# A change to a kernel

A Trainium2 kernel in Tile. Each change is traced through the code before it is run; then its result is given, and at the end why.

## The inputs

From the reference program:

~~~python
D_MODEL = 1024
BATCH = 1
SEQ = 1024
DEPTH = 2
N_EVEN = (DEPTH + 1) // 2
N_ODD = DEPTH // 2
SSD_HEADS = 16
SSD_HEAD_DIM = 64
SSD_INNER = SSD_HEADS * SSD_HEAD_DIM
SSD_GROUPS = 4
SSD_STATE = 128
SSD_CONV = 4
SSD_CONV_PAD = (2, 1)
SSD_CHUNK = 128
SSD_XBC = SSD_INNER + 2 * SSD_GROUPS * SSD_STATE
SC_WIDTH = 1024
SC_CONV = 3
MLA_HEADS = 8
MLA_Q_RANK = 256
MLA_KV_RANK = 128
MLA_NOPE = 64
MLA_ROPE = 32
MLA_V = 64
MLA_WIDTH = MLA_HEADS * MLA_V
ROPE_THETA = 10000.0
ATTN_BLOCK = 128
ATTN_SCALE = (MLA_NOPE + MLA_ROPE) ** -0.5
POOL_WINDOWS = (2, 4, 8, 16)
POOL_GROUP = 128
POOL_WIDTH = POOL_GROUP * len(POOL_WINDOWS)
EPS = 1e-5
ALPHA = (2 * DEPTH) ** 0.25
BETA = (8 * DEPTH) ** -0.25
EVEN_SIZES = (SSD_INNER, SSD_XBC, 2 * SSD_HEADS, SC_WIDTH, SC_WIDTH, SC_WIDTH, SC_WIDTH)
ODD_SIZES = (MLA_Q_RANK, MLA_KV_RANK, MLA_ROPE, MLA_WIDTH, POOL_WIDTH, POOL_WIDTH)
EVEN_PROJ = sum(EVEN_SIZES)
ODD_PROJ = sum(ODD_SIZES)
EVEN_OUT = SSD_INNER + SC_WIDTH
~~~

The reference program's inputs, by name, type and shape:

~~~text
x: float32 [1, 1024, 1024]
positions: int32 [1, 1024]
ev_w_in: float32 [1, 1024, 7200]
ev_conv_w: float32 [1, 4, 2048]
ev_conv_b: float32 [1, 2048]
ev_a_log: float32 [1, 2, 16]
ev_dt_bias: float32 [1, 2, 16]
ev_d_skip: float32 [1, 2, 16]
ev_norm_g: float32 [1, 1024]
ev_sc_conv_w: float32 [1, 3, 1024]
ev_w_out: float32 [1, 2048, 1024]
ev_ln_g: float32 [1, 1024]
ev_ln_b: float32 [1, 1024]
od_w_in: float32 [1, 1024, 1952]
od_q_norm_g: float32 [1, 256]
od_w_uq: float32 [1, 256, 768]
od_kv_norm_g: float32 [1, 128]
od_w_ukv: float32 [1, 128, 1024]
od_pool_w: float32 [1, 4, 128, 128]
od_pool_scale: float32 [1, 512]
od_w_out: float32 [1, 1024, 1024]
od_ln_g: float32 [1, 1024]
od_ln_b: float32 [1, 1024]
~~~

## The kernel

This version passes the check below. Parts that the changes do not touch are left out, as marked.

~~~python
from contextlib import ExitStack
import numpy as np
import concourse.bass as bass
import concourse.tile as tile
from concourse import mybir
from concourse._compat import with_exitstack
F32 = mybir.dt.float32
F32R = mybir.dt.float32r
I32 = mybir.dt.int32
AF = mybir.ActivationFunctionType
ALU = mybir.AluOpType
AX = mybir.AxisListType
PSUM = bass.MemoryType.PSUM
DRAM = bass.MemoryType.DRAM
P = 128
S = 1024
D = 1024
KD = D // P
HALF = 512
NB = S // P
G = 4
# ... lines 22 to 27 left out
NEG = np.float32(-1e30)
def col_range(key):
    kd = key[0]
    if kd == "X":
        return 1024 + 128 * key[1]
    if kd == "B":
        return 2048 + 128 * key[1]
    if kd == "C":
        return 2560 + 128 * key[1]
    if kd == "br":
        return 3104 + 1024 * key[1] + 128 * key[2]
    raise KeyError(key)
def wtile(inputs, key):
    kd = key[0]
    w0 = np.asarray(inputs["ev_w_in"])[0]
    if kd == "Z":
        t = w0[512 * key[2]:512 * key[2] + 512, 256 * key[1]:256 * key[1] + 256]
        return t.reshape(4, P, 256).transpose(1, 0, 2).reshape(P, 1024)
    if kd == "O":
        return np.asarray(inputs["ev_w_out"])[0][128 * key[1]:128 * key[1] + 128]
    if kd == "I":
        t = np.asarray(inputs["od_w_in"])[0][:, key[1]:key[1] + 128]
    else:
        c = col_range(key)
        t = w0[:, c:c + 128]
    return t.reshape(KD, P, P).transpose(1, 0, 2).reshape(P, 1024)
# ... lines 54 to 59 left out
L1_ORDER = "t0 l2 t1 l3 t2 l4 t3 l5 m0 l6 m1 l7".split()
YB_AT = (0, 1, 2, 3, 4, 5, 6, 7)
X_AT = (10, 11, 12, 13)
WOB, WOI, WOG, PI, NV, LA = 2, 3, 1, 1, 0, 2
T4B, T2B, CVB, RAWB, E2B = 1, 6, 3, 3, 4
def main_plan():
    ops = []
    queue = []
    def tile_steps(key):
        return [("fm", key, kk) for kk in range(KD)]
    def to_front(keys):
        n = 0
        while n < len(queue) and queue[n][2] != 0:
            n += 1
        queue[n:n] = [s for key in keys for s in tile_steps(key)]
    def pull(n):
        for _ in range(min(n, len(queue))):
# ... lines 77 to 83 stand in the diff
        for q in BR_ORDER:
            queue += tile_steps(("br", q, j))
    for g in range(G):
        ops.append(("z0", g))
# ... lines 88 to 94 stand in the diff
            if i > 0:
                ops.append(("p2s", g, C2[i - 1]))
        ops.append(("p2s", g, C2[-1]))
        ops.append(("p2b", g))
        if g + 1 < G:
            to_front([("X", 2 * g + 2), ("X", 2 * g + 3), ("B", g + 1), ("C", g + 1)])
        ops.append(("p3f", g, C3[0]))
        pull(FC)
        for i, c in enumerate(C3):
            if i + 1 < NB:
                ops.append(("p3f", g, C3[i + 1]))
            if g == G - 1 and i == 2:
                ops.append(("tp", 0))
            if g == G - 1 and i == NB - 1:
                ops.append(("tp", 1))
            pull(F3)
            ops.append(("p3b", g, c))
        while any(s[1][0] in ("B", "C", "X") for s in queue):
            pull(1)
    ops.append(("end",))
    ops.append(("tp", 2))
    pull(4)
    ops.append(("tp", 3))
    pull(4)
    ops += [("sw", 0, i) for i in range(SW_N)]
    pull(len(queue))
    ops.append(("sw", 1, 0))
    for n in range(NP):
        for i in range(7):
            ops.append(("sp", n, i))
            if n + 1 < NP and 0 < i + 1 < SW_N:
                ops.append(("sw", n + 1, i + 1))
        if n + 2 < NP:
            ops.append(("sw", n + 2, 0))
        if n in YA_P:
            ops.append(("ya", YA_P.index(n)))
    for c in range(len(YA_P), NB):
        ops.append(("ya", c))
    return ops
SW_N = 6
YA_P = (1, 2)
PAIRS = [p for j in range(J0, 8) for p in ((("br", 1, j), ("br", 2, j)), (("br", 3, j), ("br", 0, j)))]
NP = len(PAIRS)
ODD_ORDER = [c for j in range(4) for c in (928 + 128 * j, 1440 + 128 * j)] + [416 + 128 * j for j in range(4)]
# ... lines 139 to 145 stand in the diff
    seq += [("O", kk) for h in range(2) for kk in range(2 * KD)]
    seq += [("I", c) for c in ODD_ORDER]
# ... lines 148 to 157 stand in the diff
    w = f("ev_w_in")[0]
    w1 = f("od_w_in")[0]
    tiles = [wtile(inputs, key) for key in weight_index()]
    vec = np.zeros((P, V_N), x.dtype)
    cw = f("ev_conv_w")[0]
    vec[:, V_CONVW:V_CONVW + 64] = cw.reshape(4, 16, P).transpose(2, 1, 0).reshape(P, 64)
    vec[:, V_CONVB:V_CONVB + 16] = f("ev_conv_b")[0].reshape(16, P).T
    vec[:, V_SCW:V_SCW + 24] = f("ev_sc_conv_w")[0].reshape(3, 8, P).transpose(2, 1, 0).reshape(P, 24)
    vec[:, V_NG:V_NG + 8] = f("ev_norm_g")[0].reshape(8, P).T
# ... lines 167 to 173 stand in the diff
    consts = np.concatenate([ident, up, up.T, NEG * (1 - up), NEG * (1 - up.T)], axis=1)
    inv = np.zeros((4, 16), np.float32)
    for gi, win in enumerate(POOL_W):
        for e in range(16):
            pos = e if e < 8 else S - 16 + e
            lo, hi = max(pos - win // 2, 0), min(pos + win - win // 2, S)
            inv[gi, e] = np.float32(1.0) / np.float32(hi - lo)
    wukv = f("od_w_ukv")[0].reshape(P, 8, 128)
    return {
        "x": c(x.reshape(NB, P, D)),
        "xT": c(x.reshape(2, HALF, KD, P).transpose(0, 3, 2, 1)),
        "pos": c(f("positions")[0].reshape(NB, P).T),
        "wt": c(np.stack(tiles)),
        "wdt": c(w[:, 3072:3104].reshape(KD, P, 32).transpose(1, 0, 2)),
        "vec": vec,
# ... lines 189 to 194 stand in the diff
        "w1t": c(w1[:, :416].reshape(KD, P, 416).transpose(1, 0, 2)),
        "wuq": c(f("od_w_uq")[0].reshape(2, P, 768).transpose(1, 0, 2)),
        "wuk": c(wukv[:, :, :64].reshape(P, 512)),
        "wuv": c(wukv[:, :, 64:].reshape(P, 512)),
        "pw": c(f("od_pool_w")[0].transpose(1, 0, 2)),
        "wo1": c(f("od_w_out")[0].reshape(KD, P, 1024).transpose(1, 0, 2)),
    }
INV_FREQ = np.array([np.float32(10000.0) ** np.float32(-i / 16.0) for i in range(16)], np.float32)
def fl(ap):
    return ap.rearrange("p a b -> p (a b)")
def bc_last(ap, n):
    s = list(ap.shape)
    return ap.unsqueeze(len(s)).broadcast_to(s + [n])
def bc_mid(ap, axis, n):
    s = list(ap.shape)
    return ap.unsqueeze(axis).broadcast_to(s[:axis] + [n] + s[axis:])
class Weights:
    def __init__(self, k, pool, ahead=1):
        self.k, self.pool, self.ahead = k, pool, ahead
        self.seq, self.idx = weight_seq(), weight_index()
        self.limit = self.seq.index(("O", 0))
        self.loaded = self.done = self.used = 0
        self.raw, self.out = {}, {}
    def load(self, upto):
        while self.loaded < min(upto, self.limit):
            i = self.loaded
            raw = self.pool.tile([P, 1024], F32, name="wraw", tag="wraw", bufs=RAWB)
            self.last = self.k.nc.sync.dma_start(out=raw, in_=self.k.a["wt"][self.idx[self.seq[i]]]).ins
            self.raw[i] = raw
            self.loaded += 1
    def split(self, upto):
        nc = self.k.nc
        while self.done < min(upto, self.limit):
            i = self.done
            self.load(i + 1)
            raw = self.raw.pop(i)
            hi = self.pool.tile([P, 1024], F32R, name="whi", tag="whi", bufs=3)
            lo = self.pool.tile([P, 1024], F32R, name="wlo", tag="wlo", bufs=3)
            nc.scalar.copy(out=hi, in_=raw)
            nc.vector.tensor_tensor(out=lo, in0=raw, in1=hi.bitcast(F32), op=ALU.subtract)
            self.out[i] = (hi, lo)
            self.done += 1
            self.load(i + 2)
    def release(self):
        self.limit = len(self.seq)
        self.split(self.used + 1 + self.ahead)
    def get(self, key):
        i = self.used
        assert self.seq[i] == key, (self.seq[i], key)
        self.split(i + 1 + self.ahead)
        self.used += 1
        return self.out.pop(i)
class K:
    pass
def setup(k):
    nc, tc, ctx, a = k.nc, k.tc, k.ctx, k.a
    k.const = ctx.enter_context(tc.tile_pool(name="const", bufs=1))
    k.big = ctx.enter_context(tc.tile_pool(name="big", bufs=8))
    k.dram = ctx.enter_context(tc.tile_pool(name="dr", bufs=1, space=DRAM))
    cs = k.const.tile([P, 640], F32, name="consts")
    k.ident, k.up, k.lo = (cs[:, 128 * i:128 * i + 128] for i in range(3))
    k.mask = view(cs[:, 384:640], 2)
    k.vec = k.const.tile([P, V_N], F32, name="vec")
    def load_consts():
        nc.sync.dma_start(out=k.vec, in_=a["vec"])
        nc.sync.dma_start(out=cs, in_=a["consts"])
# ... lines 261 to 264 left out
    k.pa = ctx.enter_context(tc.tile_pool(name="psa", bufs=2, space=PSUM))
    k.pb = ctx.enter_context(tc.tile_pool(name="psb", bufs=4, space=PSUM))
def big(k, name):
    return k.big.tile([P, 4096], F32R, name=name, tag="big")
def view(t, n):
    return t.rearrange("p (a b) -> p a b", a=n)
def cody(v, bits):
    out, rest = [], v
    for b in bits:
        m, e = np.frexp(rest)
        q = np.round(m * 2.0 ** b) / 2.0 ** b * 2.0 ** int(e)
        out.append(float(q))
        rest -= q
    out.append(float(np.float32(rest)))
    return out
def rope_tables(k, tmp):
    nc, a = k.nc, k.a
    V = nc.vector
# ... lines 283 to 285 left out
    nc.sync.dma_start(out=posi, in_=a["pos"])
    invf = k.const.tile([P, 16], F32, name="invf")
    nc.sync.dma_start(out=invf, in_=a["invf"].partition_broadcast(P))
    posf = k.const.tile([P, NB], F32, name="posf")
    V.tensor_copy(out=posf, in_=posi)
    rest = t("ang")
    V.tensor_tensor(out=view(rest, NB), in0=bc_last(posf, 16), in1=bc_mid(invf, 1, NB), op=ALU.mult)
# ... lines 293 to 297 left out
        V.tensor_scalar(out=nn, in0=v, scalar1=float(1.0 / two_pi), scalar2=mag, op0=ALU.mult, op1=ALU.add)
        V.tensor_scalar(out=nn, in0=nn, scalar1=mag, scalar2=None, op0=ALU.subtract)
    nn = t("rnn")
    for i, sh in enumerate((18, 6, None)):
        if sh is not None:
# ... lines 303 to 308 left out
            for cc in cody(c - two_pi if c > np.pi else c, (9, 10)):
                q = t("rq")
                V.tensor_scalar(out=q, in0=top, scalar1=2.0 ** -sh, scalar2=cc, op0=ALU.mult, op1=ALU.mult)
                terms.append(q)
# ... lines 313 to 316 left out
        V.scalar_tensor_tensor(out=ph, in0=nn, scalar=-P1, in1=ph, op0=ALU.mult, op1=ALU.add)
# ... lines 318 to 329 left out
        V.scalar_tensor_tensor(out=acc, in0=nn, scalar=-pc, in1=acc, op0=ALU.mult, op1=ALU.add)
    lim = 3.1415925
    V.tensor_scalar(out=acc, in0=acc, scalar1=lim, scalar2=-lim, op0=ALU.min, op1=ALU.max)
    V.scalar_tensor_tensor(out=nn, in0=acc, scalar=-1.0, in1=acc, op0=ALU.mult, op1=ALU.max)
    V.tensor_scalar(out=nn, in0=nn, scalar1=-1.0, scalar2=float(np.float32(np.pi / 2)), op0=ALU.mult, op1=ALU.add)
    nc.scalar.activation(out=k.sin2[:, :, 16:32], in_=view(acc, NB), func=AF.Sin)
    nc.scalar.activation(out=k.cos2[:, :, 0:16], in_=view(nn, NB), func=AF.Sin)
    V.tensor_copy(out=k.cos2[:, :, 16:32], in_=k.cos2[:, :, 0:16])
    V.tensor_scalar(out=k.sin2[:, :, 0:16], in0=k.sin2[:, :, 16:32], scalar1=-1.0, scalar2=None, op0=ALU.mult)
def mm3(nc, out, shi, slo, mhi, mlo, start, stop):
    nc.tensor.matmul(out, shi, mhi, start=start, stop=False)
    nc.tensor.matmul(out, shi, mlo, start=False, stop=False)
    nc.tensor.matmul(out, slo, mhi, start=False, stop=stop)
def mm6(nc, outs, shi, slo, mhis, mlos, start, stop):
    for out, mhi, mlo in zip(outs, mhis, mlos):
        nc.tensor.matmul(out, shi, mhi, start=start, stop=False)
        nc.tensor.matmul(out, shi, mlo, start=False, stop=False)
    for out, mhi in zip(outs, mhis):
# ... lines 348 to 359 stand in the diff
    nc.sync.dma_start(out=alog, in_=a["alog"].partition_broadcast(P))
    dsk = tp.tile([P, 32], F32, name="dsk")
    nc.sync.dma_start(out=dsk, in_=a["dsk"].partition_broadcast(P))
    k.dsum = sp.tile([P, 16], F32, name="dsum")
# ... lines 364 to 377 stand in the diff
    V.reciprocal(out=s, in_=s)
    V.tensor_tensor(out=s, in0=s, in1=e, op=ALU.mult)
    V.tensor_tensor(out=s2, in0=s, in1=s, op=ALU.mult)
    V.tensor_scalar(out=p, in0=s2, scalar1=1.0 / 17.0, scalar2=None, op0=ALU.mult)
    for j in range(7, 0, -1):
        V.scalar_tensor_tensor(out=p, in0=p, scalar=1.0 / (2 * j + 1), in1=s2, op0=ALU.add, op1=ALU.mult)
    V.scalar_tensor_tensor(out=p, in0=p, scalar=1.0, in1=s, op0=ALU.add, op1=ALU.mult)
    V.tensor_scalar(out=X, in0=X, scalar1=0.0, scalar2=None, op0=ALU.max)
    dt = t("dt")
    V.scalar_tensor_tensor(out=dt, in0=p, scalar=2.0, in1=X, op0=ALU.mult, op1=ALU.add)
    da = t("da")
    V.scalar_tensor_tensor(out=view(da, NB), in0=view(dt, NB), scalar=-1.0, in1=bc_mid(aexp, 1, NB), op0=ALU.mult, op1=ALU.mult)
    ones = tp.tile([P, P], F32, name="ones")
    nc.vector.memset(ones, 1.0)
    cp = k.pb.tile([P, 512], F32, name="cps", tag="pb")
# ... lines 393 to 402 left out
    nc.scalar.copy(out=k.cs, in_=cp[:, 0:256])
# ... lines 404 to 406 left out
    V.tensor_tensor(out=dec, in0=cp[:, 256:512], in1=k.cs, op=ALU.subtract)
    nc.scalar.activation(out=dec, in_=dec, func=AF.Exp)
    V.tensor_scalar(out=dt, in0=dt, scalar1=0.25, scalar2=None, op0=ALU.mult)
    V.tensor_tensor(out=k.dw, in0=dec, in1=dt, op=ALU.mult)
    V.tensor_scalar(out=dt, in0=dt, scalar1=1e-37, scalar2=None, op0=ALU.max)
    nc.scalar.activation(out=dt, in_=dt, func=AF.Ln)
    V.tensor_tensor(out=k.eb, in0=dt, in1=k.cs, op=ALU.subtract)
    k.crow = k.dram.tile([NB, 2, 16 * P], F32, name="crow")
    rowT = big(k, "rowT").bitcast(F32)[:32, 0:NB * P].rearrange("p (c l) -> p c l", c=NB)
    for q in range(2):
        rp = k.pb.tile([P, 512], F32, name="rps", tag="pb")
        for c in range(4):
            nc.tensor.transpose(out=rp[:32, P * c:P * c + P], in_=k.cs[:, 32 * (4 * q + c):32 * (4 * q + c) + 32], identity=k.ident)
        nc.scalar.copy(out=fl(rowT[:, 4 * q:4 * q + 4]), in_=rp[:32])
    nc.sync.dma_start(out=k.crow.rearrange("c d (h l) -> (d h) c l", l=P), in_=rowT)
def split(nc, hi, lo, src, lo_eng, scale=None):
    if scale is None:
        nc.scalar.copy(out=hi, in_=src)
        lo_eng.tensor_tensor(out=lo, in0=src, in1=hi.bitcast(F32), op=ALU.subtract)
    else:
        nc.scalar.mul(out=hi, in_=src, mul=scale)
        nc.vector.scalar_tensor_tensor(out=lo, in0=src, scalar=scale, in1=hi.bitcast(F32), op0=ALU.mult, op1=ALU.subtract)
def layer0_main(k):
    nc, tc, a = k.nc, k.tc, k.a
    V, A, GP, PE = nc.vector, nc.scalar, nc.gpsimd, nc.tensor
    W = k.W
    k.x1d = k.dram.tile([NB, P, D], F32, name="x1d")
    k.yad = k.dram.tile([NB, P, D], F32, name="yad")
    k.ybd = k.dram.tile([NB, P, S], F32, name="ybd")
    bctx, sctx = ExitStack(), ExitStack()
    cvp = bctx.enter_context(tc.tile_pool(name="cvp", bufs=1))
    k.dts_pool = sctx.enter_context(tc.tile_pool(name="dts", bufs=1))
    dctx = ExitStack()
    dtp = dctx.enter_context(tc.tile_pool(name="dtt", bufs=1))
    wdt = dtp.tile([P, 256], F32, name="dtraw")
    nc.sync.dma_start(out=wdt, in_=a["wdt"].rearrange("p k f -> p (k f)"))
    xs = [[big(k, f"x{h}{q}").rearrange("p (s a t) -> p s a t", s=2, a=4) for q in range(2)] for h in range(2)]
# ... lines 444 to 480 stand in the diff
    def t4(name):
        return cvp.tile([P, S], F32, name=name, tag="t4", bufs=T4B)
    def t2(name, dt=F32):
        return tp.tile([P, 512], dt, name=name, tag="t2", bufs=T2B)
    def cv(name):
        return cvp.tile([P, 512], F32, name=name, tag="cv", bufs=CVB)
    def t1(name, dt=F32):
        return tp.tile([P, 256], dt, name=name, tag="t1", bufs=4)
    groups = [dict() for _ in range(G)]
    def conv_half(ps, idx, dst, h):
        w = lambda j: k.vec[:, V_CONVW + 4 * idx + j:V_CONVW + 4 * idx + j + 1]
        lo = HALF * h
        acc = cv("cacc")
        A.activation(out=acc, in_=ps[:, lo:lo + HALF], func=AF.Identity, bias=k.vec[:, V_CONVB + idx:V_CONVB + idx + 1], scale=w(2))
        for j, sh in ((1, -1), (0, -2), (3, 1)):
            a0 = -sh if h == 0 and sh < 0 else 0
            a1 = HALF - sh if h == 1 and sh > 0 else HALF
            V.scalar_tensor_tensor(out=acc[:, a0:a1], in0=ps[:, lo + a0 + sh:lo + a1 + sh], scalar=w(j), in1=acc[:, a0:a1], op0=ALU.mult, op1=ALU.add)
        th = cv("cth")
        A.activation(out=th, in_=acc, func=AF.Tanh, scale=0.5)
        if dst is None:
            dst = acc
        V.scalar_tensor_tensor(out=dst, in0=th, scalar=1.0, in1=acc, op0=ALU.add, op1=ALU.mult)
        return dst
    br = {}
    def br_conv(u, j):
        hs = [slice(0, HALF), slice(HALF, S)]
        w = lambda i: k.vec[:, V_SCW + 3 * j + i:V_SCW + 3 * j + i + 1]
        br["a"] = []
        for h in range(2):
            acc = cvp.tile([P, 512], F32, name="bra", tag="bra", bufs=2)
            A.mul(out=acc, in_=u[:, hs[h]], mul=w(1))
            for i, sh in ((0, -1), (2, 1)):
                a0 = 1 if h == 0 and sh < 0 else 0
                a1 = HALF - 1 if h == 1 and sh > 0 else HALF
                lo = HALF * h + sh
                V.scalar_tensor_tensor(out=acc[:, a0:a1], in0=u[:, lo + a0:lo + a1], scalar=w(i), in1=acc[:, a0:a1], op0=ALU.mult, op1=ALU.add)
            br["a"].append(acc)
    def fm_finish(key, ps):
        kd = key[0]
        if kd == "X":
            g, j = key[1] // 2, key[1] % 2
            st = groups[g]
            if j == 0 and "xfm" not in st:
                st["xfm"] = view(big(k, "xfm").bitcast(F32), 4)
            for h in range(2):
                conv_half(ps, key[1], st["xfm"][:, j, HALF * h:HALF * h + HALF], h)
        elif kd in ("B", "C"):
            g, q = key[1], "BC".index(kd)
            st = groups[g]
            if "xfm" not in st:
                st["xfm"] = view(big(k, "xfm").bitcast(F32), 4)
            for h in range(2):
                conv_half(ps, 8 + 4 * q + g, st["xfm"][:, 2 + q, HALF * h:HALF * h + HALF], h)
        else:
            q, j = key[1], key[2]
            hs = [slice(0, HALF), slice(HALF, S)]
            if q == 1:
                br["u"] = t4("bru")
                A.copy(out=br["u"], in_=ps)
# ... lines 541 to 547 left out
            else:
                for h in range(2):
                    th = cv("brt")
                    A.activation(out=th, in_=ps[:, hs[h]], func=AF.Tanh, scale=0.5)
                    V.scalar_tensor_tensor(out=th, in0=th, scalar=1.0, in1=ps[:, hs[h]], op0=ALU.add, op1=ALU.mult)
                    acc = br["a"][h]
                    GP.tensor_tensor(out=acc, in0=acc, in1=th, op=ALU.mult)
                    nc.sync.dma_start(out=k.ybd[j, :, hs[h]], in_=acc)
    live = {}
    def op_fm(key, kk):
        if kk == 0:
            live[key] = (W.get(key), k.pa.tile([P, 1024], F32, name="gps", tag="pa"))
        (whi, wlo), ps = live[key]
        wh, wl = view(whi, KD), view(wlo, KD)
        mm6(nc, halves(ps), wh[:, kk, :], wl[:, kk, :], *zip(*(xhl(h, kk) for h in range(2))), kk == 0, kk == KD - 1)
        if kk == KD - 1:
            del live[key]
# ... lines 565 to 573 stand in the diff
    def op_z(g, c):
        st = groups[g]
        h, o = c // 4, (c % 4) * P
        ps = k.pb.tile([P, 512], F32, name="zps", tag="pb")[:, 0:256]
        for kk in range(KD):
            wh, wl = st["zw"][kk // 4]
            mm3(nc, ps, *(t[:, o:o + P] for t in xhl(h, kk)), view(wh, 4)[:, kk % 4, :], view(wl, 4)[:, kk % 4, :], kk == 0, kk == KD - 1)
        zt = t1("zt")
        A.activation(out=zt, in_=ps, func=AF.Tanh, scale=0.5)
        V.scalar_tensor_tensor(out=st["zs"][:, c, :], in0=zt, scalar=1.0, in1=ps, op0=ALU.add, op1=ALU.mult)
    def s_cols(c):
        return slice(256 if c == NB - 1 else 0, 256 if c == 0 else 512)
    def h_cols(c):
        return slice(256 if c == 0 else 0, 256 if c == NB - 1 else 512)
    def dirs(cols):
        return slice(cols.start // 256, cols.stop // 256)
    def op_p2(g, c):
        st = groups[g]
        g4 = slice(4 * g, 4 * g + 4)
        hin = st["hin"]
        ps = k.pb.tile([P, 512], F32, name="xps", tag="pb")
        for j in range(3):
            PE.transpose(out=ps[:, P * j:P * j + P], in_=st["xfm"][:, j, P * c:P * c + P], identity=k.ident)
        A.copy(out=st["xtm"][:, c, :], in_=ps[:, 0:256])
        bhl = t1("bhl", F32R)
        bh, bl = bhl[:, 0:P], bhl[:, P:256]
        split(nc, bh, bl, ps[:, 256:384], V)
# ... lines 601 to 604 left out
        V.tensor_tensor(out=xd.rearrange("p (q h d) -> p q h d", q=2, h=HPG)[:, d], in0=bc_mid(xv, 1, d.stop - d.start), in1=bc_last(dw4[:, c, d, g4], HD), op=ALU.mult)
        xh, xl = t2("xdh", F32R), t2("xdl", F32R)
        split(nc, xh[:, cols], xl[:, cols], xd[:, cols], nc.gpsimd)
        st["s", c] = (bh, bl, xh[:, cols], xl[:, cols])
    def op_p2s(g, c):
        st = groups[g]
        g4 = slice(4 * g, 4 * g + 4)
        hin = st["hin"]
        bh, bl, xh, xl = st.pop(("s", c))
        sps = k.pb.tile([P, 512], F32, name="sps", tag="pb")
        mm3(nc, sps[:, s_cols(c)], bh, bl, xh, xl, True, True)
        for d in range(2):
# ... lines 617 to 623 left out
            elif c == (0, NB - 1)[d]:
                A.copy(out=dst, in_=src)
                st["seen", d].add(c)
            else:
                A.copy(out=dst, in_=src)
                st["late", d].append(c)
    def h_decay(g, c, d):
        o = 256 * d
        hm = t1("hm")
        GP.tensor_tensor(out=view(hm, HPG), in0=view(groups[g]["hin"][:, c, o:o + 256], HPG), in1=bc_last(et4[:, c, d, 4 * g:4 * g + 4], HD), op=ALU.mult)
        return hm
    def op_p2b(g):
        st = groups[g]
# ... lines 637 to 644 left out
    def op_p3f(g, c):
        st = groups[g]
        g4 = slice(4 * g, 4 * g + 4)
        blk = slice(P * c, P * c + P)
        cbp = k.pb.tile([P, 512], F32, name="cbp", tag="pb")[:, 0:P]
        PE.matmul(cbp, st["xfm"][:, 2, blk], st["xfm"][:, 3, blk], start=True, stop=True)
        E2 = tp.tile([P, 2, 512], F32, name="E2", tag="E2", bufs=E2B)
        E, tb = E2[:, 0], E2[:, 1]
        hs = slice(512 * g, 512 * g + 512)
        nc.sync.dma_start(out=E2, in_=k.crow[c:c + 1, :, hs].partition_broadcast(P))
        E4 = E2.rearrange("p d (h l) -> p d h l", h=HPG)
        V.tensor_tensor(out=E4, in0=E4, in1=bc_mid(k.mask, 2, HPG), op=ALU.add)
        for h in range(HPG):
            for d in range(2):
                A.activation(out=E4[:, d, h], in_=E4[:, d, h], func=AF.Exp, bias=eb4[:, c, d, 4 * g + h:4 * g + h + 1])
        V.tensor_tensor(out=E, in0=E, in1=tb, op=ALU.add)
        V.tensor_tensor(out=view(E, HPG), in0=view(E, HPG), in1=bc_mid(cbp, 1, HPG), op=ALU.mult)
        st["f", c] = E
    def op_p3b(g, c):
        st = groups[g]
        M = st.pop(("f", c))
        g4 = slice(4 * g, 4 * g + 4)
        blk = slice(P * c, P * c + P)
        xt = st["xtm"][:, c, :]
        yo = k.pb.tile([P, 512], F32, name="yo", tag="pb")
        cols = h_cols(c)
        d = dirs(cols)
        PE.matmul(yo[:, cols], st["xfm"][:, 3, blk], st["hin"][:, c, cols], start=True, stop=True)
        to = t2("to")
        tov, yov = (t.rearrange("p (d h e) -> p d h e", d=2, h=HPG)[:, d] for t in (to, yo))
        V.tensor_tensor(out=tov, in0=yov, in1=bc_last(ecs4[:, c, d, g4], HD), op=ALU.mult)
        yd = k.pb.tile([P, 512], F32, name="yd", tag="pb")[:, 0:256]
        for h in range(HPG):
            PE.matmul(yd[:, HD * h:HD * h + HD], M[:, P * h:P * h + P], xt[:, HD * h:HD * h + HD], start=True, stop=True)
# ... lines 679 to 682 left out
        V.tensor_tensor(out=ta, in0=yd, in1=ta, op=ALU.add)
        yg = t1("yg")
        GP.tensor_tensor(out=yg, in0=ta, in1=st["zs"][:, c, :], op=ALU.mult)
        A.activation(out=ta, in_=yg, func=AF.Square, accum_out=k.ssq[:, c, g:g + 1])
        nc.sync.dma_start(out=k.yad[c, :, 256 * g:256 * g + 256], in_=yg)
    def op_end():
        r = k.const.tile([P, NB], F32, name="rinv")
        V.tensor_reduce(out=r, in_=k.ssq, axis=AX.X, op=ALU.add)
        V.tensor_scalar(out=r, in0=r, scalar1=1.0 / (16 * 1024), scalar2=EPS, op0=ALU.mult, op1=ALU.add)
        GP.tensor_tensor(out=r, in0=r, in1=k.neghalf.broadcast_to([P, NB]), op=ALU.pow)
        V.tensor_scalar(out=r, in0=r, scalar1=0.25, scalar2=None, op0=ALU.mult)
# ... lines 694 to 696 left out
    T = {}
    def op_tp(kk):
        ra, rb = (W.pool.tile([P, 1024], F32, name="xtraw", tag="wraw", bufs=RAWB) for _ in range(2))
        for r, q in ((ra, kk), (rb, kk + 4)):
            nc.sync.dma_start(out=view(r, 2), in_=a["xT"][:, :, q, :].rearrange("h p t -> p h t"))
        a0, a1, b0, b1 = ra[:, 0:HALF], ra[:, HALF:S], rb[:, 0:HALF], rb[:, HALF:S]
        for o, p, q in ((a0, a1, a0), (a1, b1, a1), (b1, b1, a0), (b0, b0, b1)):
            V.tensor_tensor(out=o, in0=p, in1=q, op=ALU.subtract)
        t = big(k, "xT4").rearrange("p (s a t) -> p s a t", s=2, a=4)
        for i, r in ((0, ra), (2, rb)):
            split(nc, t[:, 0, i:i + 2, :], t[:, 1, i:i + 2, :], view(r, 2), V)
        T[kk] = t
    sp = [dict() for _ in PAIRS]
    def op_sw(n, i):
        st = sp[n]
        if i == 0:
            st["r"] = []
            for key in PAIRS[n]:
                r = W.pool.tile([P, 1024], F32, name="sraw", tag="wraw", bufs=RAWB)
                nc.sync.dma_start(out=r, in_=a["wt"][W.idx[key]])
# ... lines 717 to 742 left out
        A.copy(out=t, in_=ps)
        return t
    def comb(out, ps, t):
        V.tensor_tensor(out=out, in0=ps, in1=t, op=ALU.add)
    def silu2(h, src):
        th = cv("brt")
        A.activation(out=th, in_=src, func=AF.Tanh, scale=0.5)
        V.scalar_tensor_tensor(out=th, in0=th, scalar=1.0, in1=src, op0=ALU.add, op1=ALU.mult)
# ... lines 751 to 758 left out
        st = sp[n]
# ... lines 760 to 765 left out
        ps = st[bank]
        wh, wl = (view(t, 4) for t in st.pop(left))
        for kk in range(4):
# ... lines 769 to 820 left out
        A.mul(out=y, in_=y, mul=k.rinv[:, c:c + 1])
        ps = k.pa.tile([P, 1024], F32, name="yat", tag="pa")
        for f in range(KD):
            PE.transpose(out=ps[:, P * f:P * f + P], in_=y[:, P * f:P * f + P], identity=k.ident)
        V.tensor_tensor(out=view(y, KD), in0=view(ps, KD), in1=bc_last(k.vec[:, V_NG:V_NG + KD], P), op=ALU.mult)
# ... lines 826 to 830 left out
def row_add(k, xr, ps):
    for n in range(2):
        sl = slice(HALF * n, HALF * n + HALF)
        k.nc.vector.scalar_tensor_tensor(out=xr[:, sl], in0=xr[:, sl], scalar=ALPHA, in1=ps[n], op0=ALU.mult, op1=ALU.add)
def row_stats(k, pool, xr, ps=None):
    nc = k.nc
    V = nc.vector
    st6 = pool.tile([P, 2, 6], F32, name="st6", tag="st6", bufs=2)
    for n in range(2):
        sl = slice(HALF * n, HALF * n + HALF)
        if ps is not None:
            V.scalar_tensor_tensor(out=xr[:, sl], in0=xr[:, sl], scalar=ALPHA, in1=ps[n], op0=ALU.mult, op1=ALU.add)
        V.bn_stats(out=st6[:, n, :], in_=xr[:, sl])
    mv = pool.tile([P, 2], F32, name="mv", tag="mv", bufs=2)
    V.bn_aggr(out=mv, in_=st6)
    rs = pool.tile([P, 1], F32, name="rs", tag="rs", bufs=2)
    V.tensor_scalar(out=rs, in0=mv[:, 1:2], scalar1=EPS, scalar2=None, op0=ALU.add)
    nc.gpsimd.tensor_tensor(out=rs, in0=rs, in1=k.neghalf, op=ALU.pow)
    return mv[:, 0:1], rs
def outproj0(k):
    nc, tc, a = k.nc, k.tc, k.a
    V, A, GP, PE = nc.vector, nc.scalar, nc.gpsimd, nc.tensor
    W = k.W
# ... lines 854 to 858 left out
    by = {}
# ... lines 860 to 865 left out
    def yb_load(j):
        raw = W.pool.tile([P, D], F32, name="ybr", tag="wraw", bufs=RAWB)
# ... lines 868 to 877 left out
        V.tensor_scalar(out=nm, in0=mean, scalar1=-1.0, scalar2=None, op0=ALU.mult)
        A.activation(out=xr, in_=xr, func=AF.Identity, bias=nm)
        A.mul(out=xr, in_=xr, mul=rs)
# ... lines 881 to 888 left out
        ps = k.pa.tile([P, 1024], F32, name="lnt2", tag="pa")
# ... lines 890 to 893 left out
    for h in range(2):
        ps = []
        for c in range(4):
            if c < 2:
                t = k.pa.tile([P, 1024], F32, name="ops", tag="pa")
                ps.append([t[:, 0:HALF], t[:, HALF:D]])
            else:
                ps.append([k.pb.tile([P, 512], F32, name="ops", tag="pb") for _ in range(2)])
        def gemm(kk, c, w):
            mm6(nc, ps[c], *yhl(kk, 4 * h + c), halves(w[0]), halves(w[1]), kk == 0, kk == 2 * KD - 1)
        for kk in range(2 * KD - 2):
# ... lines 905 to 929 left out
def layer1_in(k):
    nc, tc, a = k.nc, k.tc, k.a
    V, A, GP, PE = nc.vector, nc.scalar, nc.gpsimd, nc.tensor
    W = k.W
# ... lines 934 to 936 left out
    for q in range(4):
        raw = W.pool.tile([P, 1024], F32, name="w1raw", tag="wraw", bufs=RAWB)
# ... lines 939 to 942 left out
    st = {}
# ... lines 944 to 948 left out
        ps = k.pb.tile([P, 512], F32, name="tps", tag="pb")
        for kk in range(KD):
            mm3(nc, ps[:, 0:416], k.x1hi[h][:, kk, o:o + P], k.x1lo[h][:, kk, o:o + P], w1h[:, kk, :], w1l[:, kk, :], kk == 0, kk == KD - 1)
        ss = pool.tile([P, 2], F32, name="ss2", tag="ss2", bufs=2)
        A.activation(out=k.qkt[:, c, 0:256], in_=ps[:, 0:256], func=AF.Square, accum_out=ss[:, 0:1])
        A.activation(out=k.qkt[:, c, 256:384], in_=ps[:, 256:384], func=AF.Square, accum_out=ss[:, 1:2])
        V.tensor_scalar(out=ss[:, 0:1], in0=ss[:, 0:1], scalar1=1.0 / 256, scalar2=EPS, op0=ALU.mult, op1=ALU.add)
        V.tensor_scalar(out=ss[:, 1:2], in0=ss[:, 1:2], scalar1=1.0 / 128, scalar2=EPS, op0=ALU.mult, op1=ALU.add)
        GP.tensor_tensor(out=ss, in0=ss, in1=k.neghalf.broadcast_to([P, 2]), op=ALU.pow)
        V.tensor_scalar(out=k.qkt[:, c, 0:256], in0=ps[:, 0:256], scalar1=ss[:, 0:1], scalar2=None, op0=ALU.mult)
        V.tensor_scalar(out=k.qkt[:, c, 256:384], in0=ps[:, 256:384], scalar1=ss[:, 1:2], scalar2=None, op0=ALU.mult)
        m1 = pool.tile([P, 2, 32], F32, name="m1", tag="m1", bufs=2)
        V.tensor_tensor(out=m1[:, 0, :], in0=ps[:, 384:416], in1=k.cos2[:, c, :], op=ALU.mult)
        V.tensor_tensor(out=m1[:, 1, 0:16], in0=ps[:, 400:416], in1=k.sin2[:, c, 0:16], op=ALU.mult)
        V.tensor_tensor(out=m1[:, 1, 16:32], in0=ps[:, 384:400], in1=k.sin2[:, c, 16:32], op=ALU.mult)
        V.tensor_tensor(out=k.krt[:, c, :], in0=m1[:, 0, :], in1=m1[:, 1, :], op=ALU.add)
    return tok
def layer1_fm(k, tok, ln_t, close0):
    nc, tc, a = k.nc, k.tc, k.a
    V, A, GP, PE = nc.vector, nc.scalar, nc.gpsimd, nc.tensor
    W = k.W
    wts, parts_ps = {}, {}
    tiles = [("I", c) for c in ODD_ORDER]
# ... lines 972 to 974 left out
        whi, wlo = wts[i]
        wh, wl = view(whi, KD), view(wlo, KD)
        ps = k.pb.tile([P, 512], F32, name="fps", tag="pb")
        for kk in range(KD):
# ... lines 979 to 990 left out
    invc = pool.tile([P, 4, 16], F32, name="invc")
# ... lines 992 to 999 left out
    k.zs = view(big(k, "zsc").bitcast(F32), 4)
# ... lines 1001 to 1003 left out
    def evac(i, h):
        ps = parts_ps.pop((i, h))
        sl = slice(HALF * h, HALF * h + HALF)
# ... lines 1007 to 1021 left out
        A.activation(out=dst, in_=ps, func=AF.Tanh, scale=0.5)
        V.scalar_tensor_tensor(out=dst, in0=dst, scalar=1.0, in1=ps, op0=ALU.add, op1=ALU.mult)
# ... lines 1024 to 1039 left out
        V.scalar_tensor_tensor(out=pf, in0=cur[:, 8:8 + S], scalar=1.0 / POOL_W[gi], in1=u[:, 8:8 + S], op0=ALU.mult, op1=ALU.subtract)
# ... lines 1041 to 1047 left out
    def pool_mm(gi):
        ph, pl = pool_in.pop(gi)
        for h in range(2):
            sl = slice(HALF * h, HALF * h + HALF)
# ... lines 1052 to 1072 left out
def layer1_wu(k):
    nc, tc, a = k.nc, k.tc, k.a
    GP = nc.gpsimd
# ... lines 1076 to 1082 left out
    for q in range(2):
        raw = k.W.pool.tile([P, 1024], F32, name="uqraw", tag="wraw", bufs=RAWB)
        nc.sync.dma_start(out=raw[:, 0:768], in_=a["wuq"][:, q, :])
        split(nc, uqh[:, q, :], uql[:, q, :], raw[:, 0:768], GP)
    raw = k.W.pool.tile([P, 1024], F32, name="ukraw", tag="wraw", bufs=RAWB)
# ... lines 1088 to 1093 left out
def layer1_up(k, pool, wu, krope, knope):
    nc = k.nc
    V, A, PE = nc.vector, nc.scalar, nc.tensor
# ... lines 1097 to 1103 left out
        ps = k.pb.tile([P, 512], F32, name="cqt", tag="pb")
# ... lines 1105 to 1116 left out
        ps = k.pa.tile([P, 1024], F32, name="qps", tag="pa")
# ... lines 1118 to 1122 left out
        A.copy(out=dst[:, :, :, 0:64], in_=qv[:, :, :, 0:64])
# ... lines 1124 to 1126 left out
        V.tensor_tensor(out=m1, in0=qv[:, :, :, 64:96], in1=cb, op=ALU.mult)
# ... lines 1128 to 1130 left out
        V.tensor_tensor(out=dst[:, :, :, 64:96], in0=m1, in1=m2, op=ALU.add)
# ... lines 1132 to 1150 left out
def attention(k):
    nc, tc, a = k.nc, k.tc, k.a
    V, A, GP, PE = nc.vector, nc.scalar, nc.gpsimd, nc.tensor
# ... lines 1154 to 1159 left out
    V.tensor_copy(out=krp[:, :, 64:96], in_=k.krt)
    def krope(h):
        ps = k.pb.tile([P, 512], F32, name="krps", tag="pb")
        for c in range(4):
            PE.transpose(out=ps[:96, P * c:P * c + P], in_=krp[:, 4 * h + c, :], identity=k.ident)
        sl = slice(HALF * h, HALF * h + HALF)
# ... lines 1166 to 1168 left out
    def prep(hd):
        qT = pool.tile([96, 2, S], F32R, name="qT", tag="qT", bufs=2)
        for h in range(2):
            sl = slice(HALF * h, HALF * h + HALF)
# ... lines 1173 to 1177 left out
    def knope(hd):
        for h in range(2):
            sl = slice(HALF * h, HALF * h + HALF)
# ... lines 1181 to 1186 left out
    def scores(hd, i):
        qT, kt = qTs[hd], kT[hd % 3]
        ps = k.pa.tile([P, 1024], F32, name="sps", tag="pa")
        blk = slice(P * i, P * i + P)
        for h in range(2):
            sl = slice(HALF * h, HALF * h + HALF)
            mm3(nc, ps[:, sl], qT[:, 0, blk], qT[:, 1, blk], kt[:, 0, sl], kt[:, 1, sl], True, True)
        nm = pool.tile([P, 1], F32, name="nm", tag="nm", bufs=3)
        V.tensor_reduce(out=nm, in_=ps, axis=AX.X, op=ALU.max)
        V.tensor_scalar(out=nm, in0=nm, scalar1=-ATT_SCALE, scalar2=None, op0=ALU.mult)
        pt = pool.tile([P, S], F32, name="pt", tag="pt", bufs=3)
        sm = pool.tile([P, 1], F32, name="sm", tag="sm", bufs=3)
        A.activation(out=pt, in_=ps, func=AF.Exp, bias=nm, scale=ATT_SCALE, accum_out=sm)
# ... lines 1200 to 1203 left out
    def trans(hd, i, pt):
# ... lines 1205 to 1209 left out
        for h in range(2):
            ps = k.pb.tile([P, 512], F32, name="tps2", tag="pb")
            for c in range(4):
                PE.transpose(out=ps[:, P * c:P * c + P], in_=pt[:, P * (4 * h + c):P * (4 * h + c) + P], identity=k.ident)
            pv = view(ps, 4)
            split(nc, PT[:, 0, 4 * h:4 * h + 4, o:o + P], PT[:, 1, 4 * h:4 * h + 4, o:o + P], pv, V)
    def pv(hd, q, part):
        PT = PTs[hd, q]
        h = q // 2
        if q % 2 == 0 and part == 0:
            Ys[hd, h] = k.pb.tile([P, 512], F32, name="yps", tag="pb")
        y = Ys[hd, h]
        o = (q % 2) * 256
        for c in range(4 * part, 4 * part + 4):
            vt = k.vv[c // 4][:, c % 4, hd, :]
            if c > 0:
                PE.matmul(y[0:64, o:o + 256], vt[:, 0:64], PT[:, 1, c, :], start=False, stop=False)
            PE.matmul(y[:, o:o + 256], vt, PT[:, 0, c, :], start=c == 0, stop=c == NB - 1)
            if c == 0:
                PE.matmul(y[0:64, o:o + 256], vt[:, 0:64], PT[:, 1, c, :], start=False, stop=False)
        if part == 1:
            po = 64 * (hd % 2)
            t = pool.tile([P, 512], F32, name="yt", tag="yt", bufs=2)[po:po + 64]
            A.copy(out=t[:, 0:256], in_=y[64:128, o:o + 256])
            A.copy(out=t[:, 256:512], in_=y[0:64, o:o + 256])
            GP.tensor_tensor(out=t[:, 0:256], in0=t[:, 256:512], in1=t[:, 0:256], op=ALU.add)
            z = k.zs[po:po + 64, hd // 2, 256 * q:256 * q + 256]
# ... lines 1237 to 1243 left out
    for n, (hd, i) in enumerate(work):
# ... lines 1245 to 1252 left out
        if op1 is not None and len(op1.next) + len(op1.raws) > 4 and n % WOI == 0:
            op1.split()
# ... lines 1255 to 1263 left out
        if pvq:
            pv(*pvq.pop(0))
# ... lines 1266 to 1268 left out
    while pvq:
        pv(*pvq.pop(0))
# ... lines 1271 to 1274 left out
class OutProj1:
# ... lines 1276 to 1283 left out
    def load(self):
        k = self.k
        sq = self.next.pop(0)
        raw = self.pool.tile([P, D], F32, name="woraw", tag="woraw", bufs=WOB)
        k.nc.sync.dma_start(out=raw, in_=k.a["wo1"][:, 4 * sq[0] + sq[1], :])
        self.raws.append((sq, raw))
    def split(self):
        k = self.k
        (s, q), raw = self.raws.pop(0)
        if s not in self.wo:
            self.wo[s] = [view(big(k, f"wo{s}{x}"), 4) for x in "hl"]
        h, l = self.wo[s]
        split(k.nc, h[:, q, :], l[:, q, :], raw, k.nc.gpsimd if s == 1 and q % 2 < WOG else k.nc.vector)
    def part(self, c, s):
        k, nc = self.k, self.k.nc
        blk = slice(P * c, P * c + P)
        y = self.pool.tile([P, 2, 4, P], F32R, name="yhl", tag="yhl", bufs=2)
        src = k.yd if s == 1 else k.zs
        split(nc, y[:, 0], y[:, 1], src[:, :, blk], nc.vector, scale=0.5)
        if s == 1:
            if c % 4 < 2:
                ps = k.pa.tile([P, 1024], F32, name="o1ps", tag="pa")
                self.ps[c] = [ps[:, 0:HALF], ps[:, HALF:D]]
            else:
                self.ps[c] = [k.pb.tile([P, 512], F32, name="o1ps", tag="pb") for _ in range(2)]
# ... lines 1309 to 1314 left out
    def run(self, out):
        k, nc, tc, a = self.k, self.k.nc, self.k.tc, self.k.a
        V, GP = nc.vector, nc.gpsimd
        with tc.tile_pool(name="op1", bufs=1) as pool:
            lng = pool.tile([P, D], F32, name="lng1")
            lnb = pool.tile([P, D], F32, name="lnb1")
            nc.sync.dma_start(out=lng, in_=a["ln"][2:3, :].partition_broadcast(P))
            nc.sync.dma_start(out=lnb, in_=a["ln"][3:4, :].partition_broadcast(P))
            while self.raws or self.next:
                if self.raws:
                    self.split()
                if self.next:
                    self.load()
            for c in range(NB):
                blk = slice(P * c, P * c + P)
# ... lines 1330 to 1335 left out
                hs = [slice(0, HALF), slice(HALF, D)]
# ... lines 1337 to 1342 left out
                    nc.sync.dma_start(out=out[blk, hs[n]], in_=xn[:, hs[n]])
def build(ctx, tc, a, out):
    k = K()
    k.nc, k.tc, k.ctx, k.a = tc.nc, tc, ctx, a
    setup(k)
    k.wctx = ExitStack()
    k.W = Weights(k, k.wctx.enter_context(tc.tile_pool(name="w0", bufs=2)))
    layer0_main(k)
    outproj0(k)
    attention(k).run(out)
    return k
@with_exitstack
# ... lines 1355 to 1361 stand in the diff
    arrays = pack(inputs)
    nc = _bacc.Bacc("TRN2", target_bir_lowering=False, num_devices=1, dynamic_dma_scratch_size=1024)
    feeds, args = {}, []
    for name in NAMES:
        arr = np.ascontiguousarray(arrays[name])
        feeds[f"in_{name}_dram"] = arr
        args.append(nc.dram_tensor(f"in_{name}_dram", arr.shape, mybir.dt.from_np(arr.dtype), kind="ExternalInput").ap())
    args.append(nc.dram_tensor("out_0_dram", (S, D), F32, kind="ExternalOutput").ap())
    with tile.TileContext(nc, schedule_with_timeline_sim=True) as tc:
        kernel_body(tc, *args)
    r = _run(nc, [feeds], core_ids=[0])
    return r.results[0]["out_0_dram"].reshape(1, S, D)
~~~

## The check

Each version is built for the chip and then run in the instruction-level simulator with its race detector on. The run must end, and the outputs must be finite and agree with the reference within bounds. A version can fail by a data race, a semaphore race, a deadlock, NaN or inf, wrong values, a read of memory that it has not written, or a refusal by the build. The simulator fills memory that was never written with NaN and refuses most reads of bytes that still belong to an earlier tile. Tile gives a tile its slot at its first write; tiles of one tag take their slots in the order in which the code first writes them, while other ready work may be reordered; a deadlock over slots is found when the kernel is built. The race detector takes semaphore waits and drains, with what follows from them, as order. Queue order serves between TensorE's matmuls and transposes, except in the row-tile case below; on another engine it does not order a compute instruction's write after an earlier compute instruction's read, whatever the distance. It also counts as data races, when nothing orders them, two engines on one PSUM bank and 32-partition quadrant, reads included; two matmuls from different row tiles of one tiling mode into one bank and quadrant; and two Pool instructions in which different Q7 cores both read or both write the same 16 partitions, the cores being counted from each operand's start partition. A wait on an engine's compute instruction covers its earlier compute instructions. Most reads of SBUF or PSUM bytes last written under another tensor's name are refused, padding included.

## Change 1, to the kernel above

~~~diff
--- before.py
+++ after.py
@@ -77,7 +77,6 @@
             ops.append(queue.pop(0))
     for key in (("B", 0), ("C", 0), ("X", 0), ("X", 1)):
         queue += tile_steps(key)
-    pull(8)
     ops.append(("dt",))
     pull(len(queue))
     for j in range(J0):
@@ -88,7 +87,8 @@
         pull(FB)
         for i, c in enumerate(C2):
             ops.append(("p2", g, c))
-            ops.append(("z", g, c))
+            if g > 0:
+                ops.append(("z", g, c))
             pull(F2)
             if (g, i) == ROPE_AT:
                 ops.append(("rope",))
@@ -139,7 +139,7 @@
 def weight_seq():
     seq = []
     for op in main_plan():
-        if op[0] == "z0":
+        if op[0] == "z0" and op[1] > 0:
             seq += [("Z", op[1], 0), ("Z", op[1], 1)]
         elif op[0] == "fm" and op[2] == 0:
             seq.append(op[1])
@@ -148,10 +148,10 @@
     return seq
 def weight_index():
     idx = {}
-    for key in weight_seq() + [key for p in PAIRS for key in p]:
+    for key in weight_seq() + [("Z", 0, 0), ("Z", 0, 1)] + [key for p in PAIRS for key in p]:
         idx.setdefault(key, len(idx))
     return idx
-V_CONVW, V_CONVB, V_SCW, V_NG, V_QG, V_KVG, V_PS, V_DTB, V_N = 0, 64, 80, 104, 112, 114, 115, 119, 120
+V_CONVW, V_CONVB, V_SCW, V_NG, V_QG, V_KVG, V_PS, V_N = 0, 64, 80, 104, 112, 114, 115, 119
 def pack(inputs):
     f = lambda n: np.asarray(inputs[n])
     x = f("x")[0]
@@ -167,7 +167,6 @@
     vec[:, V_QG:V_QG + 2] = f("od_q_norm_g")[0].reshape(2, P).T
     vec[:, V_KVG:V_KVG + 1] = f("od_kv_norm_g")[0].reshape(1, P).T
     vec[:, V_PS:V_PS + 4] = f("od_pool_scale")[0].reshape(4, P).T
-    vec[:32, V_DTB] = f("ev_dt_bias")[0].reshape(32)
     c = np.ascontiguousarray
     ident = np.eye(P, dtype=np.float32)
     up = np.triu(np.ones((P, P), np.float32))
@@ -189,6 +188,7 @@
         "consts": consts,
         "alog": c(f("ev_a_log")[0].reshape(1, 32)),
         "dsk": c(f("ev_d_skip")[0].reshape(1, 32)),
+        "dtb": c(f("ev_dt_bias")[0].reshape(1, 32)),
         "ln": c(np.stack([f("ev_ln_g")[0], f("ev_ln_b")[0], f("od_ln_g")[0], f("od_ln_b")[0]])),
         "invf": INV_FREQ.reshape(1, 16),
         "invc": inv.reshape(1, 64),
@@ -348,12 +348,7 @@
         nc.tensor.matmul(out, slo, mhi, start=False, stop=stop)
 def halves(t):
     return [t[:, 0:HALF], t[:, HALF:2 * HALF]]
-def dt_path(k, tp, ps):
-    nc = k.nc
-    dtT = tp.tile([64, 1024], F32, name="dtT")
-    nc.scalar.activation(out=dtT, in_=ps[:64], func=AF.Identity, bias=k.vec[:64, V_DTB:V_DTB + 1])
-    return lambda: dt_chain(k, tp, dtT)
-def dt_chain(k, tp, dtT):
+def dt_chain(k, tp, X):
     nc, a, sp = k.nc, k.a, k.dts_pool
     V = nc.vector
     alog = tp.tile([P, 32], F32, name="alog")
@@ -364,14 +359,8 @@
     V.tensor_tensor(out=k.dsum, in0=dsk[:, 0:16], in1=dsk[:, 16:32], op=ALU.add)
     aexp = tp.tile([P, 32], F32, name="aexp")
     nc.scalar.activation(out=aexp, in_=alog, func=AF.Exp)
-    pt = k.pb.tile([P, 512], F32, name="dps", tag="pb")
-    for c in range(NB):
-        nc.tensor.transpose(out=pt[:, 64 * c:64 * c + 64], in_=dtT[:, P * c:P * c + P], identity=k.ident[:64, :64])
     t = lambda nm: tp.tile([P, 256], F32, name=nm)
-    X, e, s, s2, p = t("dx"), t("de"), t("dsv"), t("ds2"), t("dp")
-    pv = view(pt, NB)
-    nc.scalar.copy(out=view(X, NB), in_=pv[:, :, 0:32])
-    V.tensor_tensor(out=view(X, NB), in0=pv[:, :, 32:64], in1=view(X, NB), op=ALU.add)
+    e, s, s2, p = t("de"), t("dsv"), t("ds2"), t("dp")
     V.scalar_tensor_tensor(out=e, in0=X, scalar=-1.0, in1=X, op0=ALU.mult, op1=ALU.max)
     nc.scalar.activation(out=e, in_=e, func=AF.Exp, scale=-1.0)
     V.tensor_scalar(out=s, in0=e, scalar1=2.0, scalar2=None, op0=ALU.add)
@@ -444,37 +433,62 @@
     def xhl(h, kk):
         t = xs[h][kk // 4]
         return t[:, 0, kk % 4, :], t[:, 1, kk % 4, :]
-    whl = dtp.tile([P, KD, 64], F32R, name="dthl")
-    split(nc, whl[:, :, 0:32], whl[:, :, 32:64], view(wdt, KD), V)
-    ps = k.pa.tile([P, 1024], F32, name="dtg", tag="pa")
+    zdh, zdl = (dtp.tile([P, KD, 288], F32R, name=f"zd{x}") for x in "hl")
+    zps = []
+    for c in range(NB):
+        if c < 4:
+            if c % 2 == 0:
+                zp = k.pa.tile([P, 1024], F32, name="zdp", tag="pa")
+            zps.append(zp[:, HALF * (c % 2):HALF * (c % 2) + 288])
+        else:
+            zps.append(k.pb.tile([P, 512], F32, name="zdp", tag="pb")[:, 0:288])
+        if c % 2 == 1 and c < 4:
+            zps.append(view(zp, 2)[:, :, 0:288])
+    zpair, zps = [zps[2], zps[5]], zps[0:2] + zps[3:5] + zps[6:]
     for kk in range(KD):
+        if kk % 4 == 0:
+            zr = view(dtp.tile([P, 1024], F32, name="zraw", tag="zraw", bufs=1), 4)
+            zsrc = a["wt"][W.idx["Z", 0, kk // 4]].rearrange("p (k f) -> p k f", k=4)
+            nc.sync.dma_start(out=zr[:, 0:1], in_=zsrc[:, 0:1])
         raw = view(W.pool.tile([P, 1024], F32, name="xraw", tag="wraw", bufs=RAWB), 2)
         if kk == 0:
-            for h in range(2):
-                nc.sync.dma_start(out=raw[:, h, :], in_=a["xT"][h, :, kk, :])
+            nc.sync.dma_start(out=raw[:, 0, :], in_=a["xT"][0, :, kk, :])
+            nc.sync.dma_start(out=wdt, in_=a["wdt"].rearrange("p k f -> p (k f)"))
+            nc.sync.dma_start(out=raw[:, 1, :], in_=a["xT"][1, :, kk, :])
         else:
             nc.sync.dma_start(out=raw, in_=a["xT"][:, :, kk, :].rearrange("h p t -> p h t"))
+        if kk % 4 == 0:
+            nc.sync.dma_start(out=zr[:, 1:4], in_=zsrc[:, 1:4])
+        split(nc, zdh[:, kk, 0:256], zdl[:, kk, 0:256], zr[:, kk % 4], V)
         for h in range(2):
             split(nc, *xhl(h, kk), raw[:, h, :], V)
+            if kk + h == 0:
+                split(nc, zdh[:, :, 256:288], zdl[:, :, 256:288], view(wdt, KD), V)
         if kk == 1:
             k.load_consts()
         if kk == 5:
             W.load(1)
-        for h in range(2):
-            sl = slice(HALF * h, HALF * h + HALF)
-            if kk > 0:
-                PE.matmul(ps[:32, sl], whl[:, kk, 0:32], xhl(h, kk)[1], start=False, stop=False)
-            PE.matmul(ps[:64, sl], whl[:, kk, :], xhl(h, kk)[0], start=kk == 0, stop=kk == KD - 1)
-            if kk == 0:
-                PE.matmul(ps[:32, sl], whl[:, kk, 0:32], xhl(h, kk)[1], start=False, stop=False)
+        for c in range(NB):
+            o = (c % 4) * P
+            mm3(nc, zps[c], *(t[:, o:o + P] for t in xhl(c // 4, kk)), zdh[:, kk, :], zdl[:, kk, :], kk == 0, kk == KD - 1)
     W.split(1)
-    dt_finish = dt_path(k, dtp, ps)
     k.cos2 = k.const.tile([P, NB, 32], F32, name="cos2")
     k.sin2 = k.const.tile([P, NB, 32], F32, name="sin2")
     tp = eb4 = dw4 = ecs4 = et4 = None
     def op_dt():
         nonlocal tp, eb4, dw4, ecs4, et4
-        dt_finish()
+        st = groups[0]
+        zx = big(k, "zx").bitcast(F32)
+        st["zs"], st["xtm"] = view(zx[:, 0:2048], NB), view(zx[:, 2048:4096], NB)
+        X = dtp.tile([P, 256], F32, name="dx")
+        dtb = dtp.tile([P, 32], F32, name="dtb")
+        nc.sync.dma_start(out=dtb, in_=a["dtb"].partition_broadcast(P))
+        for c, n, p in [(0, 2, zpair[0]), (2, 2, zpair[1])] + [(c, 1, zps[c].unsqueeze(1)) for c in range(4, NB)]:
+            V.tensor_tensor(out=view(X, NB)[:, c:c + n], in0=p[:, :, 256:288], in1=bc_mid(dtb, 1, n), op=ALU.add)
+            zt = view(cv("zt")[:, 0:256 * n], n)
+            A.activation(out=zt, in_=p[:, :, 0:256], func=AF.Tanh, scale=0.5)
+            V.scalar_tensor_tensor(out=st["zs"][:, c:c + n], in0=zt, scalar=1.0, in1=p[:, :, 0:256], op0=ALU.add, op1=ALU.mult)
+        dt_chain(k, dtp, X)
         dctx.close()
         tp = sctx.enter_context(tc.tile_pool(name="ssdt", bufs=1))
         eb4, dw4, ecs4, et4 = (t.rearrange("p (c d h) -> p c d h", c=NB, d=2) for t in (k.eb, k.dw, k.ecs, k.etot))
@@ -565,9 +579,10 @@
             fm_finish(key, ps)
     def op_z0(g):
         st = groups[g]
-        st["zw"] = (W.get(("Z", g, 0)), W.get(("Z", g, 1)))
-        zx = big(k, "zx").bitcast(F32)
-        st["zs"], st["xtm"] = view(zx[:, 0:2048], NB), view(zx[:, 2048:4096], NB)
+        if g > 0:
+            st["zw"] = (W.get(("Z", g, 0)), W.get(("Z", g, 1)))
+            zx = big(k, "zx").bitcast(F32)
+            st["zs"], st["xtm"] = view(zx[:, 0:2048], NB), view(zx[:, 2048:4096], NB)
         st["hin"] = view(big(k, "hin").bitcast(F32), NB)
         for d in range(2):
             st["seen", d], st["late", d] = set(), []
@@ -1355,7 +1370,7 @@
 def kernel_body(ctx, tc, *args):
     *ins, out = args
     build(ctx, tc, dict(zip(NAMES, ins)), out)
-NAMES = ["x", "xT", "pos", "wt", "wdt", "vec", "consts", "alog", "dsk", "ln", "invf", "invc", "w1t", "wuq", "wuk", "wuv", "pw", "wo1"]
+NAMES = ["x", "xT", "pos", "wt", "wdt", "vec", "consts", "alog", "dsk", "dtb", "ln", "invf", "invc", "w1t", "wuq", "wuk", "wuv", "pw", "wo1"]
 def kernel(**inputs):
     import concourse.bacc as _bacc
     from concourse.bass_utils import run_bass_kernel_spmd as _run
~~~

### Trace

1. The hunks in order.
 - `main_plan`: drops `pull(8)` before `("dt",)`; `("z", g, c)` only for g > 0.
 - `weight_seq`/`weight_index`: Z keys of group 0 leave the sequence but stay in the index.
 - `V_DTB` goes, `V_N` 120 to 119; new input `dtb` in `pack` and `NAMES`.
 - `dt_path` and the transposes of `dtT` in `dt_chain` go; `dt_chain` takes `X`.
 - `layer0_main`: `zdh`/`zdl` [P,8,288], eight PSUM accumulators over tags `pa` and `pb`, tag `zraw`, a `wdt` load in the loop, group 0's z and dt in one product.
 - `op_dt` evacuates, and allocates `zx`; `op_z0` skips that for g = 0.

2. Plan and weight order. Ops now begin with `dt`, then 32 `fm` steps for B0, C0, X0, X1. `weight_seq` begins B0, C0, X0, X1. `W.get` is called at `fm` kk 0 and in `op_z0` for g > 0 only, which is where the sequence keeps Z keys, so the assert `self.seq[i] == key` holds. `W.idx["Z", 0, kk // 4]` exists because `weight_index` adds both keys; `pack` stacks over the same index, so the slot holds the right tile.

3. Which weights? `wtile` for ("Z",0,q) takes rows 512q.. and columns 0:256, laid as [P, 4, 256]. The loop reads `zr[:, kk % 4]` from tile `kk // 4`: kk = 0 is rows 0:128, kk = 5 is tile 1, slab 1, rows 640:768. That matches x row block kk.

4. Accumulator list. c=0 appends [0], c=1 [1] then pair [2]; c=2 [3], c=3 [4], pair [5]; c=4..7 are [6..9]. `zpair` takes 2 and 5; `zps` becomes 0,1,3,4,6..9, eight entries in chunk order.
 Banks: `pa` is 2 tiles of 4 KiB, 4 banks; `pb` is 4 banks; 8 in all. Each output is 288 fp32, 1152 bytes from a bank start. Can one group's start clear another? The Trainium skill's PSUM page says `first_mm` clears the whole 2 KiB bank it writes, and only that bank; each accumulator has its own, so eight open groups do not disturb each other.

5. Are 8 occupied banks a slot deadlock? Between the loop and `op_dt` there is only `W.split(1)` and two const tiles, with no PSUM. `op_dt` evacuates all eight before `dt_chain` first writes `cps` (tag `pb`), and the first `gps` comes afterwards. If an `fm` still preceded `dt`, it would ask for `pa` first; the removed `pull(8)` is what takes that away. Closed.

6. The product. `mm3` has stationary `xhl(c // 4, kk)` columns o:o+128, moving `zdh[:, kk, :]`, 288 wide. For c=5: half 1, o=128, tokens 640:768. Output is token by feature. The three terms are xhi·whi, xhi·wlo, xlo·whi, the same three the old dt product held. `start` is kk 0, `stop` kk 7.

7. Who writes `zdh` before the first matmul? At kk=0 `split(nc, zdh[:, kk, 0:256], ...)` writes columns 0:256, and at `kk + h == 0` columns 256:288 are written for all eight kk. At kk=3 the 0:256 part comes from `zr[:, 3]`, loaded by `zr[:, 1:4]` at kk=0. All reads are covered.
 The hunk leaves the earlier `nc.sync.dma_start(out=wdt, ...)` standing, so `wdt` is loaded twice with the same bytes; Tile orders a write after a write, and the reader follows the second.

8. `zraw` has one slot. The kk=4 DMA waits for the kk=3 split, which needs only DMAs issued ahead of it on the sync queue. Does `wraw` (3 slots) starve? After kk=5 `W.load(1)` takes one slot until `W.split(1)`; kk=6 and 7 use the others as their splits end. No cycle.

9. `op_dt` operands. For n=2, `p` is [P,2,288], slices [P,2,32] and [P,2,256]; `cv("zt")[:, 0:512]` viewed by 2 matches. For n=1, unsqueeze gives [P,1,288], and zt is [P,1,256]. `bc_mid(dtb, 1, n)` is [P,n,32]. Each VectorE instruction has one PSUM input. Reading two banks in one instruction is allowed on trn2. ScalarE and VectorE share these banks: is that a collision? Accesses to the same tile by two engines are serialised by Tile per bank. `cv` and `groups` are defined later in the function but before `op_dt` is called.
 X[:, c, :] is dt plus bias for token block c, the old layout; bias order is the same 32 values. zs has the formula of `op_z`.

10. `big` slots. xs hold 4; `zx` is now first written in `op_dt`, then `rowT`, then xfm, hin. After `rowT` is freed the peak with the next xfm is 4 + zx + xfm + hin + xfm = 8, as the pool has.

11. SBUF space. `dtp`: dtraw 1024, zdh and zdl 18432, zraw 4096, dx 1024, dtb 128, alog/dsk/aexp 384, four chain tiles 4096, dt and da 2048, ones 512: 31744; `dec`, if taken there, gives 32768. `dctx.close()` comes before `tp` opens, and `tp` holds t2 12288, E2 16384, t1 4096: 32768, already fitting beside the same outer pools. So the peak need not grow, though lines 393 to 406, partly left out, may add tiles.

12. Other readers. `st["zw"]` is read in `op_z`, which g = 0 no longer runs; the left-out `op_p2b` lines are unseen. `V_DTB` was used only in `dt_path`. `NAMES` matches the key `dtb`, and the DMA broadcast has the form of `alog`.

13. Weighing. No fault was followed to a failure. The riskiest new access is the set of eight open accumulators over all PSUM banks, closed by one bank each and by evacuation in `op_dt` before `cps`. The remaining doubt is the SBUF sum in `dtp`, whose total depends on a few unseen lines. The forecast is a pass.

Verdict before the run: it passes the check (chance of passing: 80 in 100).

### Result

The version passed the check. It also gave the right result on a Trainium2 chip.

## Why change 1 passed

A near version deadlocked:

~~~text
DeadlockException: Deadlock detected!
Tile whi_625 (needed by I-627, InstTensorCopy from kernel.py::234) is waiting for a slot of tag 'whi' (without tag= or offset=, a tile's tag is its name) of pool 'w0' (bufs=3); all of that tag's slots are held by whi_373, whi_381, whi_554.
Tile wraw_772 (needed by I-773, InstDMACopy from kernel.py::223) is waiting for a slot of tag 'wraw' (without tag= or offset=, a tile's tag is its name) of pool 'w0' (bufs=3); all of that tag's slots are held by wraw_558, wraw_629, wraw_700.
Tile gps_387 (needed by I-388, InstMatmult from kernel.py::346) is waiting for a slot of tag 'pa' of pool 'psa' (bufs=2); all of that tag's slots are held by zdp_97, zdp_98.
[cut]
~~~

From that version to this one:

~~~diff
--- before.py
+++ after.py
@@ -78,5 +78,4 @@
     for key in (("B", 0), ("C", 0), ("X", 0), ("X", 1)):
         queue += tile_steps(key)
-    pull(8)
     ops.append(("dt",))
     pull(len(queue))
~~~

The danger lies between the eight accumulators and the first `fm` step. They fill both `pa` slots and all four `pb` slots, and they are read out only in `op_dt`.

The near version kept `pull(8)` before `ops.append(("dt",))`, so all eight B0 steps came first. `op_fm` at `kk == 0` writes `gps`, tag `pa`. The message states this wait: `gps_387` wants a `pa` slot, held by `zdp_97` and `zdp_98`.

Why the readout could not simply run early is likely this, since the message is cut. B0's `fm_finish` writes four `cv` tiles (`cacc`, `cth`, twice), and they precede `cv("zt")` in code. It also takes `xfm` before `zx`. Tiles of one tag are first written in code order, so `zt` stands behind `cacc`, `cacc` needs `gps`, and `gps` needs the banks that `zt`'s instructions release. The `whi` and `wraw` waits are likely backlog.

The rule is the stated Tile slot order; the printed part of the message shows the `pa` wait, not the order within `cv` or `big`. With `pull(8)` gone, `op_dt` empties all eight banks before `cps` and before any `gps`.

The original kernel had `pull(8)` safely: `dtg` took one `pa` slot, and `dt_path` copied it to `dtT` before the plan ran.

The trace in hindsight. Step 5 decided it: it names the removed `pull(8)` and the `pa` request that would come first. It does not say why the readout could not overtake; the order within `cv` and `big` likely supplies that.

Step 12 is false in "`V_DTB` was used only in `dt_path`": `pack` also wrote `vec[:32, V_DTB]`, and the same change removes that line.

The recounts hold: 1152 bytes per accumulator, 31744 and 32768 bytes in `dtp`, 32768 in `tp`, eight `big` slots. Step 11 rested on left-out lines and a guess about `dec`; step 12 left `op_p2b` unseen. The pass settles the space doubt, and the chip run gave the right result.

To carry over. When a change makes accumulators hold every slot of a PSUM tag until a later op, check that no op coded before that readout asks for the tag, and that the readout's own tiles do not queue, in their tags, behind tiles that need it.
